# A change to a kernel

A Trainium2 kernel in raw Bass. Each change is traced through the code before it is run; then its result is given, and at the end why.

## The inputs

From the reference program:

~~~python
D_MODEL = 1024
BATCH = 1
SEQ = 512
DEPTH = 1
D_MIX = D_MODEL
D_ATT = D_MIX // 2
D_HYENA = D_MIX - D_ATT
DIFF_HEAD_DIM = 64
V_HEAD_DIM = 2 * DIFF_HEAD_DIM
N_DIFF_HEADS = D_ATT // V_HEAD_DIM
N_HYENA_GROUPS = 8
HYENA_GROUP_DIM = D_HYENA // N_HYENA_GROUPS
D_IN = 3 * D_ATT + 3 * D_HYENA
HYENA_SHORT_CONV = 3
HYENA_EMB_DIM = 33
HYENA_FILTER_ORDER = 64
HYENA_DECAY_TARGET = 1e-2
HYENA_FAST_DECAY = 0.3
HYENA_SLOW_DECAY = 1.5
D_FF = 2816
REL_BUCKETS = 32
REL_MAX_DIST = 128
Q_BLOCK = 128
RMS_EPS = 1e-6
kernel_name = "hymba_diffattn_hyena_macaron_encoder"
F32 = jnp.float32
_drawn_inputs = setup_inputs
def setup_inputs(seed: int = 0) -> dict:
    key = jax.random.key(seed)
    ks = iter(jax.random.split(key, 48))
    def nrm(shape, scale):
        return jax.random.normal(next(ks), shape, F32) * scale
    def gain(shape):
        return 1.0 + nrm(shape, 0.02)
    D, L, FO, E = D_MODEL, DEPTH, HYENA_FILTER_ORDER, HYENA_EMB_DIM
    return {
        "x": nrm((BATCH, SEQ, D), 1.0),
        "rel_bias": nrm((REL_BUCKETS, N_DIFF_HEADS), 0.2),
        "ffn1_norm": gain((L, D)),
        "ffn1_w_gate": nrm((L, D, D_FF), D ** -0.5),
        "ffn1_w_up": nrm((L, D, D_FF), D ** -0.5),
        "ffn1_w_down": nrm((L, D_FF, D), D_FF ** -0.5),
        "mix_norm": gain((L, D)),
        "w_in": nrm((L, D, D_IN), D ** -0.5),
        "lambda_q1": nrm((L, DIFF_HEAD_DIM), 0.1),
        "lambda_k1": nrm((L, DIFF_HEAD_DIM), 0.1),
        "lambda_q2": nrm((L, DIFF_HEAD_DIM), 0.1),
        "lambda_k2": nrm((L, DIFF_HEAD_DIM), 0.1),
        "diff_subln": gain((L, V_HEAD_DIM)),
        "hy_conv_w": nrm((L, HYENA_SHORT_CONV, 3 * D_HYENA), HYENA_SHORT_CONV ** -0.5),
        "hy_conv_b": nrm((L, 3 * D_HYENA), 0.02),
        "hy_f_w1": nrm((L, E, FO), E ** -0.5),
        "hy_f_b1": nrm((L, FO), 0.02),
        "hy_f_w2": nrm((L, FO, FO), FO ** -0.5),
        "hy_f_b2": nrm((L, FO), 0.02),
        "hy_f_w3": nrm((L, FO, FO), FO ** -0.5),
        "hy_f_b3": nrm((L, FO), 0.02),
        "hy_f_w4": nrm((L, FO, 2 * D_HYENA), FO ** -0.5),
        "hy_f_freq": gain((L, FO)),
        "hy_bias": nrm((L, D_HYENA), 1.0),
        "hy_out_norm": gain((L, D_HYENA)),
        "w_out": nrm((L, D_MIX, D), D_MIX ** -0.5),
        "ffn2_norm": gain((L, D)),
        "ffn2_w_gate": nrm((L, D, D_FF), D ** -0.5),
        "ffn2_w_up": nrm((L, D, D_FF), D ** -0.5),
        "ffn2_w_down": nrm((L, D_FF, D), D_FF ** -0.5),
        "final_norm": gain((D,)),
    }
def setup_inputs(seed=0):
    import zlib
    import numpy as np
    out = dict(_drawn_inputs(seed))
    spreads = {}
    factors = {'ffn1_norm': 4.617,
     'lambda_k1': 8.0,
     'lambda_q2': 8.0,
     'diff_subln': 7.276,
     'hy_conv_b': 2.856,
     'hy_f_b1': 3.487,
     'hy_f_b2': 3.319,
     'hy_f_b3': 2.706,
     'hy_f_freq': 5.004,
     'hy_out_norm': 5.692,
     'ffn2_norm': 8.0,
     'final_norm': 2.777}
    for name, (base, spread) in spreads.items():
        noise = np.random.default_rng([zlib.crc32(name.encode()), seed]).standard_normal(out[name].shape)
        drawn = base * np.exp(spread * noise) if base else spread * noise
        out[name] = __import__('jax').numpy.asarray(drawn.astype(out[name].dtype))
    for name, factor in factors.items():
        out[name] = (out[name] * factor).astype(out[name].dtype)
    return out
~~~

## The kernel

This version passes the check below. Parts that the changes do not touch are left out, as marked.

~~~python
from contextlib import ExitStack
import math
import numpy as np
import concourse.bass as bass
from concourse import mybir
F32 = mybir.dt.float32
F32R = mybir.dt.float32r
ALU = mybir.AluOpType
ACT = mybir.ActivationFunctionType
AX = mybir.AxisListType
P = 128
D = 1024
S = 512
FF = 2816
KD = D // P
NF = FF // P
NT = S // P
HEADS = 4
DK = 64
# ... lines 20 to 29 left out
RAW = 4
SPLIT = 2
# ... lines 32 to 35 left out
N_OUT = N_MIX + 6 * HEADS
N_FF2 = N_OUT + KD
# ... lines 38 to 44 stand in the diff
SEQ += [(m, h) for h in range(HEADS) for m in ((0, 1, 2, 3) if h < 3 else (0, 1, 3, 2))]
TILE_OF = {mg: n for n, mg in enumerate(SEQ)}
TAPPED = [n for n, (m, g) in enumerate(SEQ) if m >= 3]
FQ = S // 2
FORWARD_BANKS = (4, 5, 6, 7)
INV_BANKS = (4, 5, 1, 4)
# ... lines 51 to 56 left out
COLS = {}
# ... lines 58 to 67 left out
def build(nc, a, out):
    ctx = ExitStack()
    with ctx:
        def sem(name):
            return ctx.enter_context(nc.semaphore(name))
# ... lines 73 to 75 left out
        def place(name, shape, dt=F32, at=None):
            size = 4 * int(np.prod(shape[1:]))
            if at is None:
                line = LINE if size >= 512 else 32
                at = base + (top[0] - base + line - 1) // line * line
                top[0] = at + size
            t = nc.alloc_sbuf_tensor_at(name, shape, dt, offset=at)
            return t, at
        resid, resid_at = place("resid", [P, KD, S])
        x_hi, x_hi_at = place("x_hi", [P, KD, S], F32R)
        x_lo, x_lo_at = place("x_lo", [P, KD, S], F32R)
        raw, _ = place("raw", [P, RAW, 8, P])
        w_hi, _ = place("w_hi", [P, SPLIT, 8, P], F32R)
        w_lo, _ = place("w_lo", [P, SPLIT, 8, P], F32R)
        ident, _ = place("ident", [P, P])
        ones, _ = place("ones", [P, P])
        halves, _ = place("halves", [P, P])
        cols, _ = place("cols", [P, NCOLS])
        eps, _ = place("eps", [P, 1])
        rinv, _ = place("rinv", [P, S])
        ssq, _ = place("ssq", [P, S])
        lam_in, lam_in_at = place("lam_in", [P, 4, DK])
        lam, _ = place("lam", [P, 8])
        mix_r, _ = place("mix_r", [P, 48])
        soft, _ = place("soft", [P, 8])
        x_r, _ = place("x_r", [P, 16])
        k_hi, k_hi_at = place("k_hi", [P, S], F32R)
        cos_t, _ = place("cos_t", [P, NT, FQ])
        sin_t, _ = place("sin_t", [P, NT, FQ])
        cos_u, _ = place("cos_u", [P, 2, FQ])
        sin_u, _ = place("sin_u", [P, 2, FQ])
        cos_i, _ = place("cos_i", [P, 2, FQ + 1])
        sin_i, _ = place("sin_i", [P, 2, FQ])
# ... lines 109 to 111 left out
        mlp_k, _ = place("mlp_k", [P, S])
        _, vec_at = place("vec_room", [P, 2, S])
        hid_at = top[0]
        h_hi, _ = place("h_hi", [P, NF, S], F32R)
        h_lo, _ = place("h_lo", [P, NF, S], F32R)
# ... lines 117 to 122 left out
        bias, bias_at = place("bias", [P, 2, bias_w])
        q_t, q_t_at = place("q_t", [P, S])
        k_t, k_t_at = place("k_t", [P, S])
        v_t, _ = place("v_t", [P, S])
        v_nat, _ = place("v_nat", [P, NT, P])
# ... lines 128 to 130 left out
        zpad, _ = place("zpad", [P, 3, 520])
        x0c, _ = place("x0c", [P, NG, S])
        vx, _ = place("vx", [P, NG, S])
        vx_nat, vx_nat_at = place("vx_nat", [P, NT, S])
        q_hi, _ = place("q_hi", [P, S], F32R)
        assert top[0] <= end
        q_lo, _ = place("q_lo", [P, S], F32R, at=q_t_at)
        k_lo, _ = place("k_lo", [P, S], F32R, at=k_t_at)
        sq, _ = place("sq", [P, 2, S], at=silu_at)
        logit, _ = place("logit", [P, 2, S], at=silu_at)
        prob, _ = place("prob", [P, 2, S], at=tmp2_at)
        conv, _ = place("conv", [P, 2, S], at=vec_at)
        vec, _ = place("vec", [HEADS, 2 * S], at=vec_at)
        decay, _ = place("decay", [P, NT, S], at=attn_at)
        w4, _ = place("w4", [P, D_HY], at=att_o_at)
        w4_back, _ = place("w4_back", [P, D_HY], at=att_o_at + 4 * S)
        bias_row, _ = place("bias_row", [1, D_HY], at=att_o_at + 8 * S)
        end_u, _ = place("end_u", [1, FQ], at=att_o_at + 12 * S)
        ksig, _ = place("ksig", [P, 4, S], at=attn_t_at)
        kern_p, _ = place("kern_p", [P, NT, S], at=resid_at)
        kern_q, _ = place("kern_q", [P, NT, S], at=resid_at + 4 * NT * S)
        sig0, _ = place("sig0", [P, 4, S], at=hsum_at)
        sig1, _ = place("sig1", [P, 4, S], at=vx_nat_at)
        prod, _ = place("prod", [P, 4, S], at=hdiff_at)
# ... lines 155 to 161 stand in the diff
        w2, _ = place("w2", [FO, FO], at=lam_in_at + 4 * FO)
        w3, _ = place("w3", [FO, 2 * FO], at=lam_in_at + 8 * FO)
        rel, _ = place("rel", [BUCKETS, HEADS], at=late_at + 4 * (4 * S + FO))
        onehot, _ = place("onehot", [BUCKETS, 2 * S], at=late_at + 4 * 5 * S)
        ma_hi, _ = place("ma_hi", [P, HEADS, S], F32R, at=q_t_at)
        ma_lo, _ = place("ma_lo", [P, HEADS, S], F32R, at=tmp2_at)
        mh_hi, _ = place("mh_hi", [P, NG, S], F32R, at=hdiff_at)
        mh_lo, _ = place("mh_lo", [P, NG, S], F32R, at=vx_nat_at)
        x_fin, _ = place("x_fin", [P, KD, S], at=x_lo_at)
        o_nat, _ = place("o_nat", [P, NT, D], at=x_hi_at)
        rcol, _ = place("rcol", [P, 8], at=silu_at)
        bank = [ctx.enter_context(nc.psum_tensor(f"bank{i}", [P, S], F32)) for i in range(8)]
        vec_dram = nc.dram_tensor("vec_dram", [HEADS, 2 * S], F32, kind="Internal").ap()
# ... lines 175 to 191 stand in the diff
        tok_inv, tok_spread = sem("tok_inv"), sem("tok_spread")
        gate_scaled, gate_act, up_scaled, h_made, h_hi_made, h_split = (
            sem(n) for n in ("gate_scaled", "gate_act", "up_scaled", "h_made", "h_hi_made", "h_split"))
        mlp_sum, mlp_arg, mlp_act, vec_sum, vec_set = (
            sem(n) for n in ("mlp_sum", "mlp_arg", "mlp_act", "vec_sum", "vec_set"))
        lam_dot, lam_exp = sem("lam_dot"), sem("lam_exp")
        w4_set, filt_sum, filt_read, filt_set = sem("w4_set"), sem("filt_sum"), sem("filt_read"), sem("filt_set")
        resid_saved, resid_back = sem("resid_saved"), sem("resid_back")
        qk_hi_made, qk_split = sem("qk_hi_made"), sem("qk_split")
        proj_read, score_sum, logit_set, prob_set, attn_set, r0_set = (
            sem(n) for n in ("proj_read", "score_sum", "logit_set", "prob_set", "attn_set", "r0_set"))
        v_turned, v_set, attn_turned, attn_t_set, pv_sum, att_sq, att_o_set = (
            sem(n) for n in ("v_turned", "v_set", "attn_turned", "attn_t_set", "pv_sum", "att_sq", "att_o_set"))
        tap_set, vx_set, vx_turned, vx_nat_set = (
            sem(n) for n in ("tap_set", "vx_set", "vx_turned", "vx_nat_set"))
# ... lines 207 to 210 left out
        hy_sq, hy_col_sum, hy_root, hy_inv, hy_wide, hy_spread, hy_scaled, mh_hi_made, mh_split = (
            sem(n) for n in ("hy_sq", "hy_col_sum", "hy_root", "hy_inv", "hy_wide", "hy_spread", "hy_scaled",
                             "mh_hi_made", "mh_split"))
        att_col_sum, att_mean, att_root, att_inv, att_spread, att_scaled, ma_hi_made, ma_split, out_sum = (
            sem(n) for n in ("att_col_sum", "att_mean", "att_root", "att_inv", "att_spread", "att_scaled",
                             "ma_hi_made", "ma_split", "out_sum"))
        fin_set, fin_turned, col_sum, col_root, rcol_set, out_even, out_odd = (
            sem(n) for n in ("fin_set", "fin_turned", "col_sum", "col_root", "rcol_set", "out_even", "out_odd"))
        dve_chain = sem("dve_chain")
        def wait(eng, s, count):
            if not (isinstance(count, int) and count <= 0):
                eng.wait_ge(s, count)
        def number(n0, stride=0, i=0):
            return n0 + i * stride if stride else n0
        def col(name, k=0):
# ... lines 226 to 231 stand in the diff
        block = ctx.enter_context(nc.Block())
        @block.sync
        def _(sp):
            def load(src, kb, n0, stride=0, i=0):
                slot = n0 % RAW
                wait(sp, w_split, number(n0 - RAW + 1, stride, i))
                dst = raw[:, slot, 0:kb, :]
                if src.shape[1] != kb:
                    dst = dst.rearrange("p (k j) c -> p k (j c)", j=2)
                sp.dma_start(dst, src).then_inc(raw_landed[slot], 16)
            def others():
                sp.dma_start(z_t[:], a["c_z"]).then_inc(mlp_landed, 16)
                sp.dma_start(lam_in[:].rearrange("p k d -> p (k d)"), a["lambdas"].to_broadcast([P, 4 * DK])).then_inc(lam_landed, 16)
                sp.dma_start(rel[:], a["rel_bias"]).then_inc(late_landed, 16)
                sp.dma_start(onehot[:], a["c_onehot"]).then_inc(late_landed, 16)
                sp.dma_start(cos_t[:], a["c_cos"].rearrange("(t p) f -> p t f", p=P)).then_inc(dft_landed, 16)
                sp.dma_start(sin_t[:], a["c_sin"].rearrange("(t p) f -> p t f", p=P)).then_inc(dft_landed, 16)
                sp.dma_start(cos_u[:], a["c_cos_u"].rearrange("(t p) f -> p t f", p=P)).then_inc(dft_landed, 16)
                sp.dma_start(sin_u[:], a["c_sin_u"].rearrange("(t p) f -> p t f", p=P)).then_inc(dft_landed, 16)
                sp.dma_start(cos_i[:], a["c_cos_i"].rearrange("(t p) f -> p t f", p=P)).then_inc(dft_landed, 16)
                sp.dma_start(sin_i[:], a["c_sin_i"].rearrange("(t p) f -> p t f", p=P)).then_inc(dft_landed, 16)
            def mlp_weights():
                sp.wait_ge(lam_dot, 2)
                for dst, name in ((w1[:], "hy_f_w1"), (w2[:], "hy_f_w2"), (w3[:, 0:FO], "hy_f_w3"), (w3[:, FO:P], "hy_f_w3")):
                    sp.dma_start(dst, a[name][0]).then_inc(mlp_landed, 16)
            def gate_up(wg, wu, n_first):
                g, u = (w.rearrange("f p k c -> (f p) k c") for w in (wg, wu))
                def body(i):
                    for b in range(2):
# ... lines 261 to 280 stand in the diff
                    body(0)
                    body(1)
                with sp.Fori(2, NF // 2) as i:
                    body(i)
            def down(wd, n_first):
                w = wd.rearrange("d p k c -> (d p) k c")
                with sp.Fori(0, 2) as i:
# ... lines 288 to 297 stand in the diff
            mlp_weights()
            down(a["ffn1_w_down"], N_DOWN1)
            w = a["w_in"]
            for n, (m, g) in enumerate(SEQ):
                load(w[NG * m + g], KD, N_MIX + n)
                if n == 3:
                    sp.wait_ge(w_used, N_MIX)
                    sp.dma_start(decay[:], a["c_decay"].rearrange("(t p) c -> p t c", p=P)).then_inc(filt_landed, 16)
                    for half in range(2):
                        rows = slice(half * FO, (half + 1) * FO)
                        sp.dma_start(w4[rows, :], a["hy_f_w4"][0][:, 0:D_HY]).then_inc(filt_landed, 16)
                        sp.dma_start(w4_back[rows, :], a["hy_f_w4"][0][:, D_HY:]).then_inc(filt_landed, 16)
                    sp.dma_start(bias_row[:], a["hy_bias"]).then_inc(filt_landed, 16)
                    sp.dma_start(end_u[:], a["c_end_u"]).then_inc(filt_landed, 16)
# ... lines 312 to 331 left out
        def _(pool):
            nc.gpsimd.memset(ones[:], 1.0).then_inc(consts_set, 1)
            nc.gpsimd.memset(eps[:], EPS).then_inc(consts_set, 1)
# ... lines 335 to 339 left out
            def squares(s):
                wait(pool, ssq_summed, s - 1)
                pool.wait_ge(ssq_added, (KD + 1) * (s - 1) + 1)
                nc.gpsimd.memset(ssq[:], 0.0).then_inc(ssq_added, 1)
                with pool.Fori(0, KD // 2) as i:
                    for b in range(2):
# ... lines 346 to 352 stand in the diff
            pool.wait_ge(vec_stored, 16)
            pool.wait_ge(w_used, N_MIX)
            nc.gpsimd.memset(zpad[:], 0.0).then_inc(pads_set, 1)
            for h in range(HEADS):
                wait(pool, logit_set, 2 * NT * (h - 1))
                toeplitz = bass.AP(vec_dram.tensor, vec_dram.offset + h * 2 * S, [[1, P], [1, bias_w]])
                pool.dma_start(bias[:, h % 2, :], toeplitz).then_inc(bias_landed[h % 2], 16)
            squares(2)
            squares(3)
# ... lines 362 to 368 stand in the diff
                wait(act, w_used, number(n0 - SPLIT + 1, stride, i))
                nc.scalar.copy(w_hi[:, half, 0:kb, :], raw[:, slot, 0:kb, :]).then_inc(w_hi_made, 1)
            def resid_block(s, j, stride=0, i=0, middle=None):
                at = number(j, stride, i)
                def square():
                    act.wait_ge(ssq_added, number((KD + 1) * (s - 1) + j + 1, stride, i))
                    nc.scalar.activation(sq[:, j % 2, :], resid[:, at, :], ACT.Square).then_inc(resid_sq, 1)
# ... lines 376 to 378 left out
                if s < 3:
                    nc.scalar.activation(x_hi[:, at, :], resid[:, at, :], ACT.Copy,
                                         scale=cols[:, bass.ds(at + COLS[GAIN[s]], 1)]).then_inc(x_hi_made, 1)
# ... lines 382 to 384 left out
            def root(s):
                act.wait_ge(ssq_summed, s)
                nc.scalar.activation(x_r[:, 4:8], bank[7][:, 0:NT], ACT.Sqrt, bias=eps[:], scale=1.0 / D).then_inc(root_made, 1)
# ... lines 388 to 391 left out
            def gate_up(ffn, n_first, i, first=False):
                for b in range(2):
                    f0 = NF * ffn + b
                    n = n_first + 2 * b
                    early = first and b == 0
                    head = early and ffn == 0
# ... lines 398 to 415 stand in the diff
            def down(s, i, last=False, sines=False):
                for j in range(4):
# ... lines 418 to 421 left out
                            mlp_sin((4 * i + j) // 2 - 1)
                    resid_block(s, j, 4, i, middle=(lambda: split(8, N_MIX + 1)) if (s, i, j) == (1, 1, 3) else None)
# ... lines 424 to 453 stand in the diff
            with act.Fori(1, NF // 2) as i:
# ... lines 455 to 457 left out
            def exps(h, qb):
                for c in range(2):
                    n = 2 * (NT * h + qb) + c
                    act.wait_ge(logit_set, n + 1)
                    wait(act, attn_set, NT * h + qb)
                    at = 16 + 2 * (NT * h + qb) + c
                    nc.scalar.activation(prob[:, c, :], logit[:, c, :], ACT.Exp, bias=stat[:, c:c + 1],
                                         scale=-1.0, accum_out=stat[:, at:at + 1]).then_inc(prob_set, 1)
            def tap(n):
# ... lines 467 to 470 left out
                dst = x0c[:, g, :] if m == 3 else conv[:, m - 4, :]
                nc.scalar.activation(dst, zpad[:, m - 3, 1:S + 1], ACT.Identity, bias=col("conv_b", 4 * (m - 3) + g),
                                     scale=col("conv_w", 12 + 4 * (m - 3) + g)).then_inc(tap_set, 1)
# ... lines 474 to 480 left out
            def qk_high(h, m):
                hi, src = ((q_hi, q_t), (k_hi, k_t))[m]
# ... lines 483 to 514 left out
            def att_roots(part):
                h0, h1 = ATT_ROOTS[part]
                act.wait_ge(att_mean, h1)
                nc.scalar.activation(stat[:, 80 + NT * h0:80 + NT * h1], stat[:, 64 + NT * h0:64 + NT * h1], ACT.Sqrt,
                                     bias=eps[:], scale=1.0 / P).then_inc(att_root, 1)
# ... lines 520 to 643 left out
        def _(dve):
# ... lines 645 to 649 left out
            def split(kb, n0, stride=0, i=0):
                slot, half = n0 % RAW, n0 % SPLIT
                dve.wait_ge(w_hi_made, number(n0 + 1, stride, i))
                nc.vector.tensor_tensor(w_lo[:, half, 0:kb, :], raw[:, slot, 0:kb, :],
                                        w_hi[:, half, 0:kb, :].bitcast(F32), ALU.subtract).then_inc(w_split, 1)
            def resid_add(s, j, stride=0, i=0):
                at = number(j, stride, i)
                per = PER_BLOCK[s]
                if s == 2:
                    if j % 2 == 0:
                        dve.wait_ge(out_sum, j // 2 + 1)
                    else:
                        dve.wait_ge(w_used, N_OUT + OUT_TILES.index((0, j // 2)) + 1)
                    dve.wait_ge(resid_back, 16)
                    acc = bank[OUT_BANKS[j // 2][j % 2]][:]
                else:
                    dve.wait_ge(w_used, number(N_STAGE[s] + per * (j + 1), per * stride, i))
                    acc = bank[4 + j % 2][:]
                if s == 2:
                    ins = nc.vector.tensor_tensor(resid[:, at, :], resid[:, at, :], acc, ALU.add)
                else:
                    ins = nc.vector.scalar_tensor_tensor(resid[:, at, :], acc, 0.5, resid[:, at, :], ALU.mult, ALU.add)
                ins.then_inc(resid_set, 1)
            def x_low(j):
# ... lines 674 to 684 stand in the diff
            def x_rinv():
                dve.wait_ge(x_spread, 1)
                nc.vector.tensor_copy(rinv[:], bank[7][:]).then_inc(rinv_made, 1)
                dve.wait_ge(rinv_made, 1)
            def resid_split(s, j, stride=0, i=0):
                at = number(j, stride, i)
                dve.wait_ge(x_hi_made, number(KD * s + j + 1, stride, i))
                nc.vector.scalar_tensor_tensor(x_lo[:, at, :], resid[:, at, :], cols[:, bass.ds(at + COLS[GAIN[s]], 1)],
                                               x_hi[:, at, :].bitcast(F32), ALU.mult, ALU.subtract).then_inc(x_split, 1)
            def invert(s):
                dve.wait_ge(root_made, s)
                nc.vector.reciprocal(x_r[:, 8:12], x_r[:, 4:8]).then_inc(tok_inv, 1)
# ... lines 697 to 700 left out
            def mlp_argument(k):
# ... lines 702 to 711 left out
                def turns():
                    link(nc.vector.tensor_scalar(turns_of, turns_of, ROUND, None, ALU.subtract))
# ... lines 714 to 720 left out
            def gate_up(ffn, n_first, i, first=False):
                for b in range(2):
                    f0 = NF * ffn + b
                    n = n_first + 2 * b
                    early = first and b == 0
                    head = early and ffn == 0
# ... lines 727 to 735 stand in the diff
                        invert(2 * ffn)
# ... lines 737 to 743 stand in the diff
                    if early and not head:
                        split(8, n + 3, 4, i)
# ... lines 746 to 750 left out
                    nc.vector.tensor_tensor(h_lo[:, at, :], bank[2 + b][:], h_hi[:, at, :].bitcast(F32),
                                            ALU.subtract).then_inc(h_split, 1)
            def down(s, i, last=False, arguments=False):
                for j in range(4):
# ... lines 755 to 764 left out
                    else:
                        at = number(j, 4, i)
# ... lines 767 to 781 stand in the diff
                gate_up(0, N_FF1, i, first=i == 0)
            for k in range(2):
                dve.wait_ge(vec_sum, k + 1)
                nc.vector.tensor_scalar(vec[:, k * S:(k + 1) * S], bank[4 + k][0:HEADS, :], DK ** 0.5, None,
                                        ALU.mult).then_inc(vec_set, 1)
            dve.wait_ge(lam_landed, 16)
            for k in range(2):
                nc.vector.tensor_tensor_reduce(lam_in[:, 2 * k, :], lam_in[:, 2 * k, :], lam_in[:, 2 * k + 1, :], 1.0, 0.0,
                                               ALU.mult, ALU.add, lam[:, k:k + 1]).then_inc(lam_dot, 1)
# ... lines 791 to 798 left out
            def project(n):
# ... lines 800 to 802 left out
                dst = (q_t, k_t, v_t)[m][:] if m < 3 else zpad[:, m - 3, 1:S + 1]
                if m == 0:
                    src, r = (x.rearrange("p (t q) -> p t q", t=NT) for x in (src, r))
                    dst = back_to_front(dst)
                nc.vector.tensor_tensor(dst, src, r, ALU.mult).then_inc(proj_read, 1)
            def split_qk(h, m):
                dve.wait_ge(qk_hi_made, 2 * h + m + 1)
                lo, src, hi = ((q_lo, q_t, q_hi), (k_lo, k_t, k_hi))[m]
                nc.vector.tensor_tensor(lo[:], src[:], hi[:].bitcast(F32), ALU.subtract).then_inc(qk_split, 1)
            def filters(t):
# ... lines 813 to 818 left out
                else:
                    nc.vector.tensor_tensor(hsum[:, 0, :], total, decay[:, 0, :], ALU.mult).then_inc(filt_read, 1)
                    dve.wait_ge(filt_read, 1)
                    first = hsum[0:1, 0, :]
# ... lines 823 to 828 left out
            def taps(n):
                m, g = SEQ[n]
                dst = x0c[:, g, :] if m == 3 else conv[:, m - 4, :]
# ... lines 832 to 864 left out
            def kernel_spectrum(k):
# ... lines 866 to 868 left out
                dst = kern_p if k < 2 else kern_q
# ... lines 870 to 1137 left out
        def _(pe):
            def tile(dst, operand, n0, stride=0, i=0, first=True, last=True, ready=None, between=None):
                half = n0 % SPLIT
                pe.wait_ge(w_split, number(n0 + 1, stride, i))
                kb = len(operand)
                for k, (hi, lo) in enumerate(operand):
                    if ready:
                        pe.wait_ge(ready[0], ready[1] + k + 1)
                    nc.tensor.matmul(dst, w_hi[:, half, k, :], hi, start=first and k == 0, stop=False)
                    nc.tensor.matmul(dst, w_hi[:, half, k, :], lo, start=False, stop=False)
                    ins = nc.tensor.matmul(dst, w_lo[:, half, k, :], hi, start=False, stop=last and k == kb - 1)
                    if between and k in between:
                        between[k]()
                ins.then_inc(w_used, 1)
            x_ops = [(x_hi[:, k, :], x_lo[:, k, :]) for k in range(KD)]
            h_ops = [(h_hi[:, k, :], h_lo[:, k, :]) for k in range(NF)]
            def sum_squares(s):
                pe.wait_ge(ssq_added, (KD + 1) * s + 1)
                for t in range(NT):
                    ins = nc.tensor.matmul(bank[7][:, t:t + 1], ssq[:, t * P:(t + 1) * P], ones[:, 0:1], start=True, stop=True)
                ins.then_inc(ssq_summed, 1)
            def spread_tokens(s):
                pe.wait_ge(tok_inv, s)
                for t in range(NT):
                    ins = nc.tensor.transpose(bank[7][:, t * P:(t + 1) * P], x_r[:, 8 + t:9 + t].to_broadcast([P, P]), ident[:])
                ins.then_inc(tok_spread, 1)
            def gate_up(ffn, n_first, i, first=False):
                for b in range(2):
                    f0 = NF * ffn + b
                    n = n_first + 2 * b
# ... lines 1168 to 1175 stand in the diff
                    if first and b == 0:
                        sum_squares(2 * ffn)
                    wait(pe, h_split, number(f0 - 1, 2, i))
                    tile(bank[2 + b][:], x_ops, n + 1, 4, i,
                         between={KD // 2: lambda: spread_tokens(2 * ffn)} if first and b == 0 else None)
            def down(s, i, first=False, mlps=False):
                for j in range(4):
                    if mlps and 4 * i + j in (1, 3, 5):
                        mlp((4 * i + j) // 2)
                    wait(pe, resid_set, number(KD * (s - 1) + j - 1, 4, i))
                    for c, (k0, kb) in enumerate(CHUNKS):
                        tile(bank[4 + j % 2][:], h_ops[k0:k0 + kb], N_STAGE[s] + 3 * j + c, 12, i,
                             first=c == 0, last=c == 2,
                             ready=(h_split, NF * (s // 2) + k0) if first and j == 0 else None)
            def mlp(k):
                src = z_t[:] if k == 0 else act3[0:FO, :]
                if k == 0:
# ... lines 1193 to 1207 stand in the diff
                for t in range(NT):
                    ins = nc.tensor.transpose(bank[7][:, t * P:(t + 1) * P], x_r[:, 8 + t:9 + t].to_broadcast([P, P]), ident[:])
                ins.then_inc(x_spread, 1)
            pe.wait_ge(consts_set, 1)
# ... lines 1212 to 1219 stand in the diff
            for k in range(2):
                nc.tensor.matmul(bank[4 + k][0:HEADS, :], rel[:], onehot[:, k * S:(k + 1) * S],
# ... lines 1222 to 1224 left out
            pe.wait_ge(vec_set, 2)
            down(1, 0, first=True, mlps=True)
            down(1, 1, mlps=True)
            def project(n, between=None):
                wait(pe, proj_read, n - 1)
                if n == 23:
                    pe.wait_ge(long_read, 3)
                tile(bank[n % 2][:], x_ops, N_MIX + n, ready=(x_split, KD) if n == 0 else None, between=between)
            def scores(h, qb):
                for c in range(2):
                    wait(pe, logit_set, 2 * (NT * h + qb) + c - 1)
                    part, block = slice(DK * c, DK * (c + 1)), slice(qb * P, (qb + 1) * P)
# ... lines 1237 to 1277 left out
            def forward(f):
                pe.wait_ge(vx_nat_set, NG)
                wait(pe, spec_read, f)
                for k, table in enumerate((cos_u, cos_u, sin_u, sin_u)):
                    part = slice(f * P, (f + 1) * P)
# ... lines 1283 to 1330 left out
            def inverse(g):
# ... lines 1332 to 1336 left out
                dst, part = bank[INV_BANKS[g]], slice(g * P, (g + 1) * P)
# ... lines 1338 to 1370 left out
            def out_half(n, jj):
                part, pair = OUT_TILES[n]
# ... lines 1373 to 1382 left out
                hi, lo = ((ma_hi, ma_lo), (mh_hi, mh_lo))[part]
                half = n % SPLIT
                dst = bank[OUT_BANKS[pair][jj]][:]
# ... lines 1386 to 1397 left out
            def first_out(between):
# ... lines 1399 to 1401 left out
                for k in range(4):
                    pe.wait_ge(mh_split, k + 1)
                    for jj in range(2):
                        dst = bank[OUT_BANKS[0][jj]][:]
# ... lines 1406 to 1521 left out
def constants():
# ... lines 1523 to 1541 left out
    hi, lo = math.log(1e-2) / 0.3, math.log(1e-2) / 1.5
    deltas = np.linspace(lo, hi, D_HY, dtype=np.float32)
# ... lines 1544 to 1553 left out
    onehot = np.zeros((BUCKETS, 2 * S))
    onehot[bucket, np.arange(2 * S - 1)] = 1.0
    return {"c_ident": f32(np.eye(P)), "c_z": f32(z.T), "c_cos": f32(cos), "c_sin": f32(sin), "c_cos_u": f32(cos_u), "c_sin_u": f32(sin_u), "c_end_u": f32(end_u),
            "c_cos_i": f32(cos_i), "c_sin_i": f32(sin_i),
            "c_decay": f32(decay), "c_onehot": f32(onehot)}
_INS = ["x", "rel_bias", "hy_f_w1", "hy_f_w2", "hy_f_w3", "hy_f_w4", "hy_bias", "w_out"]
_TILED = ["ffn1_w_gate", "ffn1_w_up", "ffn1_w_down", "w_in", "ffn2_w_gate", "ffn2_w_up", "ffn2_w_down"]
def layouts(inputs):
    get = lambda name: np.asarray(inputs[name])
    columns = np.zeros((P, NCOLS), dtype=np.float32)
    for name, key in (("ffn1_norm", "ffn1_norm"), ("mix_norm", "mix_norm"), ("ffn2_norm", "ffn2_norm"), ("final_norm", "final_norm"),
# ... lines 1565 to 1567 left out
    for n, key in enumerate(("hy_f_b1", "hy_f_b2", "hy_f_b3", "hy_f_freq")):
        columns[:, COLS["mlp"] + n] = np.tile(get(key).reshape(FO), 2)
    lambdas = np.concatenate([get(name).reshape(1, DK) for name in ("lambda_q1", "lambda_k1", "lambda_q2", "lambda_k2")], axis=1)
    made = {"x_t": get("x")[0].T, "columns": columns, "lambdas": lambdas}
# ... lines 1572 to 1589 left out
~~~

## The check

Each version is built for the chip and then run in the instruction-level simulator with its race detector on. The run must end, and the outputs must be finite and agree with the reference within bounds. A version can fail by a data race, a semaphore race, a deadlock, NaN or inf, wrong values, a read of memory that it has not written, or a refusal by the build. The simulator fills memory that was never written with NaN and refuses most reads of bytes that still belong to an earlier tile. The race detector takes semaphore waits and drains, with what follows from them, as order. Queue order serves between TensorE's matmuls and transposes, except in the row-tile case below; on another engine it does not order a compute instruction's write after an earlier compute instruction's read, whatever the distance. It also counts as data races, when nothing orders them, two engines on one PSUM bank and 32-partition quadrant, reads included; two matmuls from different row tiles of one tiling mode into one bank and quadrant; and two Pool instructions in which different Q7 cores both read or both write the same 16 partitions, the cores being counted from each operand's start partition. A wait on an engine's compute instruction covers its earlier compute instructions. Most reads of SBUF or PSUM bytes last written under another tensor's name are refused, padding included.

## Change 1, to the kernel above

~~~diff
--- before.py
+++ after.py
@@ -38,7 +38,8 @@
 N_DOWN2 = N_FF2 + 2 * NF
 N_END = N_DOWN2 + 3 * KD
 assert all(n % RAW == 0 for n in (N_DOWN1, N_MIX, N_OUT, N_FF2, N_DOWN2, N_END))
-WARM = 10
+WARM = 16
+PIECES = ((0, 2), (2, 4), (4, 8))
 OUT_TILES = [(1, 0), (1, 1), (1, 2), (1, 3), (0, 0), (0, 1), (0, 2), (0, 3)]
 OUT_BANKS = [(0, 1), (2, 3), (4, 5), (6, 7)]
 SEQ = [(4, 0), (5, 0), (4, 1), (5, 1), (4, 2), (5, 2), (4, 3), (5, 3)]
@@ -155,7 +156,9 @@
         hy_o, _ = place("hy_o", [P, NG, S], at=hsum_at)
         squares_h, _ = place("squares_h", [P, NG, S], at=hdiff_at)
         stat, _ = place("stat", [P, 256], at=lam_in_at)
-        x_nat, _ = place("x_nat", [P, NT, D], at=hid_at)
+        sq8, _ = place("sq8", [P, KD, S], at=hid_at)
+        w_hi2, _ = place("w_hi2", [P, 2, 8, P], F32R, at=hid_at + 4 * KD * S)
+        w_lo2, _ = place("w_lo2", [P, 2, 8, P], F32R, at=hid_at + 4 * (KD * S + 2 * 8 * P))
         late_at = hid_at + 4 * (2 * NF - 7) * S
         z_t, _ = place("z_t", [EMB, S], at=k_hi_at)
         w1, _ = place("w1", [EMB, FO], at=lam_in_at)
@@ -175,17 +178,17 @@
         resid_dram = nc.dram_tensor("resid_dram", [P, KD, S], F32, kind="Internal").ap()
         raw_landed = [sem(f"raw_landed{i}") for i in range(RAW)]
         w_hi_made, w_split, w_used = sem("w_hi_made"), sem("w_split"), sem("w_used")
-        early_landed = [sem(f"early_landed{n}") for n in range(2)]
+        early_landed = [sem(f"early_landed{n}") for n in range(4)]
         early_hi, early_split = sem("early_hi"), sem("early_split")
         x_landed = [sem(f"x_landed{k}") for k in range(KD)]
-        tokens_landed = [sem(f"tokens_landed{t}") for t in range(NT)]
         ident_landed, cols_landed, mlp_landed, lam_landed, dft_landed, late_landed, filt_landed = (
             sem(n) for n in ("ident_landed", "cols_landed", "mlp_landed", "lam_landed",
                              "dft_landed", "late_landed", "filt_landed"))
         vec_stored, stored = sem("vec_stored"), sem("stored")
         bias_landed = [sem(f"bias_landed{i}") for i in range(2)]
         consts_set, halves_zero, pads_set = sem("consts_set"), sem("halves_zero"), sem("pads_set")
-        x_sq, x_root, x_inv, x_spread = (sem(n) for n in ("x_sq", "x_root", "x_inv", "x_spread"))
+        x_sq, x_added, x_summed, x_root, x_inv, x_spread = (
+            sem(n) for n in ("x_sq", "x_added", "x_summed", "x_root", "x_inv", "x_spread"))
         resid_set, resid_sq, ssq_added, x_hi_made, x_split = (
             sem(n) for n in ("resid_set", "resid_sq", "ssq_added", "x_hi_made", "x_split"))
         ssq_summed, root_made, rinv_made = sem("ssq_summed"), sem("root_made"), sem("rinv_made")
@@ -226,6 +229,10 @@
             return cols[:, COLS[name] + k:COLS[name] + k + 1]
         def back_to_front(ap):
             return bass.AP(ap.tensor, ap.offset + P - 1, [ap.ap[0], [P, NT], [-1, P]])
+        def piece(eng, w, n, part):
+            k0, k1 = PIECES[part]
+            eng.dma_start(raw[:, n, k0:k1, :], w[0:P, k0:k1, :]).then_inc(
+                raw_landed[n] if part == 2 else early_landed[2 * part + n], 16)
         GAIN = ["ffn1_norm", "mix_norm", "ffn2_norm", "final_norm"]
         N_STAGE = [0, N_DOWN1, N_OUT, N_DOWN2]
         PER_BLOCK = [0, 3, 1, 3]
@@ -261,20 +268,20 @@
                         load(g[bass.ds((i * 2 + b) * P, P), :, :], KD, n_first + 2 * b, 4, i)
                         load(u[bass.ds((i * 2 + b) * P, P), :, :], KD, n_first + 2 * b + 1, 4, i)
                 if n_first == N_FF1:
+                    piece(sp, g, 0, 0)
                     x_block(0)
-                    first_half(g, 0)
-                    first_half(u, 1)
-                    x_block(2)
-                    x_block(3)
-                    second_half(g, 0)
-                    second_half(u, 1)
+                    x_block(1)
+                    piece(sp, g, 0, 1)
+                    piece(sp, u, 1, 1)
+                    for j in range(2, 4):
+                        x_block(j)
+                    piece(sp, g, 0, 2)
+                    piece(sp, u, 1, 2)
                     for j in range(4, KD):
                         x_block(j)
                     load(g[P:2 * P, :, :], KD, 2)
                     load(u[P:2 * P, :, :], KD, 3)
                     sp.dma_start(ident[:], a["c_ident"]).then_inc(ident_landed, 16)
-                    for t in range(NT):
-                        sp.dma_start(x_nat[:, t, :], a["x"][0][t * P:(t + 1) * P, :]).then_inc(tokens_landed[t], 16)
                     body(1)
                     others()
                 else:
@@ -288,10 +295,6 @@
                     for j in range(4):
                         for c, (k0, kb) in enumerate(CHUNKS):
                             load(w[bass.ds((i * 4 + j) * P, P), k0:k0 + kb, :], kb, n_first + 3 * j + c, 12, i)
-            def first_half(w, n):
-                sp.dma_start(raw[:, n, 0:KD // 2, :], w[0:P, 0:KD // 2, :]).then_inc(early_landed[n], 16)
-            def second_half(w, n):
-                sp.dma_start(raw[:, n, KD // 2:, :], w[0:P, KD // 2:, :]).then_inc(raw_landed[n], 16)
             def x_block(j):
                 sp.dma_start(resid[:, j, :], a["x_t"][j * P:(j + 1) * P, :]).then_inc(x_landed[j], 16)
             gate_up(a["ffn1_w_gate"], a["ffn1_w_up"], N_FF1)
@@ -346,7 +349,6 @@
                         pool.wait_ge(resid_sq, number(KD * (s - 1) + b + 1, 2, i))
                         pool.wait_ge(ssq_added, number((KD + 1) * (s - 1) + b + 2, 2, i))
                         nc.gpsimd.tensor_tensor(ssq[:], ssq[:], sq[:, b, :], ALU.add).then_inc(ssq_added, 1)
-            nc.gpsimd.memset(ssq[:], 0.0).then_inc(ssq_added, 1)
             pool.wait_ge(vec_set, 2)
             pool.dma_start(vec_dram, vec[:]).then_inc(vec_stored, 16)
             squares(1)
@@ -362,7 +364,7 @@
         @block.scalar
         def _(act):
             act.dma_start(cols[:], a["columns"]).then_inc(cols_landed, 16)
-            act.dma_start(resid[:, 1, :], a["x_t"][P:2 * P, :]).then_inc(x_landed[1], 16)
+            piece(act, a["ffn1_w_up"].rearrange("f p k c -> (f p) k c"), 1, 0)
             def split(kb, n0, stride=0, i=0):
                 slot, half = n0 % RAW, n0 % SPLIT
                 act.wait_ge(raw_landed[slot], number(16 * (n0 // RAW + 1), 16 * stride // RAW, i))
@@ -398,18 +400,20 @@
                     if not (first and b == 1) and not head:
                         split(8, n + 1, 4, i)
                     if head:
-                        split(8, 2)
-                        split(8, 3)
-                        x_squares()
+                        early_split(2)
+                        x_squares(0, 4)
+                        early_split(3)
+                        x_squares(4, 8)
                         x_roots()
                         nc.scalar.activation(x_r[:, 13:14], eps[:], ACT.Silu)
+                        split(8, 4)
                     elif early:
                         root(2 * ffn)
                         split(8, n + 2, 4, i)
                     act.wait_ge(gate_scaled, number(f0 + 1, 2, i))
                     wait(act, h_made, number(f0 - 1, 2, i))
                     nc.scalar.activation(silu[:, b, :], bank[b][:], ACT.Silu).then_inc(gate_act, 1)
-                    if not head:
+                    if not (first and ffn == 0):
                         split(8, n + (3 if early else 2), 4, i)
                     act.wait_ge(h_made, number(f0 + 1, 2, i))
                     nc.scalar.copy(h_hi[:, number(b, 2, i), :], bank[2 + b][:]).then_inc(h_hi_made, 1)
@@ -424,30 +428,32 @@
             def x_high(j):
                 act.wait_ge(x_landed[j], 16)
                 nc.scalar.activation(x_hi[:, j, :], resid[:, j, :], ACT.Copy, scale=col("ffn1_norm", j)).then_inc(x_hi_made, 1)
-            def half_split(n, second):
-                act.wait_ge(raw_landed[n] if second else early_landed[n], 16)
-                part = slice(KD // 2 * second, KD // 2 * (second + 1))
-                nc.scalar.copy(w_hi[:, n, part, :], raw[:, n, part, :]).then_inc(w_hi_made if second else early_hi, 1)
-            def x_squares():
-                for t in range(NT):
-                    act.wait_ge(tokens_landed[t], 16)
-                    wait(act, x_sq, t)
-                    nc.scalar.activation(sq[:].rearrange("p b s -> p (b s)"), x_nat[:, t, :], ACT.Square,
-                                         accum_out=x_r[:, t:t + 1]).then_inc(x_sq, 1)
+            def piece_split(n, part):
+                k0, k1 = PIECES[part]
+                act.wait_ge(raw_landed[n] if part == 2 else early_landed[2 * part + n], 16)
+                nc.scalar.copy(w_hi[:, n, k0:k1, :], raw[:, n, k0:k1, :]).then_inc(w_hi_made if part == 2 else early_hi, 1)
+            def early_split(n):
+                act.wait_ge(raw_landed[n], 16)
+                nc.scalar.copy(w_hi2[:, n - 2, :, :], raw[:, n, :, :]).then_inc(w_hi_made, 1)
+            def x_squares(j0, j1):
+                for j in range(j0, j1):
+                    nc.scalar.activation(sq8[:, j, :], resid[:, j, :], ACT.Square).then_inc(x_sq, 1)
             def x_roots():
-                act.wait_ge(x_sq, NT)
-                nc.scalar.activation(x_r[:, 4:8], x_r[:, 0:4], ACT.Sqrt, bias=eps[:], scale=1.0 / D).then_inc(x_root, 1)
+                act.wait_ge(x_summed, 1)
+                nc.scalar.activation(x_r[:, 4:8], bank[7][:, 0:NT], ACT.Sqrt, bias=eps[:], scale=1.0 / D).then_inc(x_root, 1)
             act.wait_ge(consts_set, 4)
             nc.scalar.activation(x_r[:, 12:13], eps[:], ACT.Sqrt)
-            half_split(0, 0)
+            piece_split(0, 0)
             act.wait_ge(cols_landed, 16)
             x_high(0)
-            half_split(1, 0)
+            piece_split(1, 0)
             x_high(1)
+            piece_split(0, 1)
+            piece_split(1, 1)
             x_high(2)
             x_high(3)
-            half_split(0, 1)
-            half_split(1, 1)
+            piece_split(0, 2)
+            piece_split(1, 2)
             for j in range(4, KD):
                 x_high(j)
             gate_up(0, N_FF1, 0, first=True)
@@ -674,11 +680,24 @@
                 dve.wait_ge(x_hi_made, j + 1)
                 nc.vector.scalar_tensor_tensor(x_lo[:, j, :], resid[:, j, :], col("ffn1_norm", j),
                                                x_hi[:, j, :].bitcast(F32), ALU.mult, ALU.subtract).then_inc(x_split, 1)
-            def half_split(n, second):
-                part = slice(KD // 2 * second, KD // 2 * (second + 1))
-                dve.wait_ge(w_hi_made if second else early_hi, n + 1)
-                nc.vector.tensor_tensor(w_lo[:, n, part, :], raw[:, n, part, :], w_hi[:, n, part, :].bitcast(F32),
-                                        ALU.subtract).then_inc(w_split if second else early_split, 1)
+            def piece_split(n, part):
+                k0, k1 = PIECES[part]
+                if part == 2:
+                    dve.wait_ge(w_hi_made, n + 1)
+                else:
+                    dve.wait_ge(early_hi, 2 * part + n + 1)
+                nc.vector.tensor_tensor(w_lo[:, n, k0:k1, :], raw[:, n, k0:k1, :], w_hi[:, n, k0:k1, :].bitcast(F32),
+                                        ALU.subtract).then_inc(w_split if part == 2 else early_split, 1)
+            def later_split(n):
+                dve.wait_ge(w_hi_made, n + 1)
+                nc.vector.tensor_tensor(w_lo2[:, n - 2, :, :], raw[:, n, :, :], w_hi2[:, n - 2, :, :].bitcast(F32),
+                                        ALU.subtract).then_inc(w_split, 1)
+            def x_sums(j0, j1):
+                for j in range(j0, j1):
+                    dve.wait_ge(x_sq, j + 1)
+                    if j > 1:
+                        dve.wait_ge(x_added, j - 1)
+                    nc.vector.tensor_tensor(ssq[:], sq8[:, 0, :] if j == 1 else ssq[:], sq8[:, j, :], ALU.add).then_inc(x_added, 1)
             def x_inverse():
                 dve.wait_ge(x_root, 1)
                 nc.vector.reciprocal(x_r[:, 8:12], x_r[:, 4:8]).then_inc(x_inv, 1)
@@ -727,9 +746,12 @@
                     if not (first and b == 1) and not head:
                         split(8, n + 1, 4, i)
                     if head:
-                        split(8, 2)
-                        split(8, 3)
+                        later_split(2)
+                        x_sums(1, 4)
+                        later_split(3)
+                        x_sums(4, 8)
                         x_inverse()
+                        split(8, 4)
                         x_rinv()
                     elif early:
                         split(8, n + 2, 4, i)
@@ -737,7 +759,7 @@
                         widen_rinv(2 * ffn)
                     dve.wait_ge(w_used, number(n + 1, 4, i))
                     nc.vector.tensor_tensor(bank[b][:], bank[b][:], rinv[:], ALU.mult).then_inc(gate_scaled, 1)
-                    if not early:
+                    if not early and not (first and ffn == 0):
                         split(8, n + 2, 4, i)
                     dve.wait_ge(w_used, number(n + 2, 4, i))
                     nc.vector.tensor_tensor(bank[2 + b][:], bank[2 + b][:], rinv[:], ALU.mult).then_inc(up_scaled, 1)
@@ -767,15 +789,17 @@
                         dve.wait_ge(resid_set, number(KD * (s - 1) + j + 1, 4, i))
                         nc.vector.tensor_scalar(x_fin[:, at, :], resid[:, at, :],
                                                 cols[:, bass.ds(at + COLS["final_norm"], 1)], None, ALU.mult).then_inc(fin_set, 1)
-            half_split(0, 0)
+            piece_split(0, 0)
             dve.wait_ge(cols_landed, 16)
             x_low(0)
-            half_split(1, 0)
+            piece_split(1, 0)
             x_low(1)
+            piece_split(0, 1)
+            piece_split(1, 1)
             x_low(2)
             x_low(3)
-            half_split(0, 1)
-            half_split(1, 1)
+            piece_split(0, 2)
+            piece_split(1, 2)
             for j in range(4, KD):
                 x_low(j)
             for i in range(4):
@@ -1168,8 +1192,9 @@
                     if first and ffn == 0:
                         if b == 0:
                             continue
-                        tile(bank[1][:], x_ops, 2)
-                        tile(bank[3][:], x_ops, 3, between={2: x_spreads})
+                        late_tile(bank[1][:], 2)
+                        x_sum()
+                        late_tile(bank[3][:], 3, between={3: x_spreads})
                         continue
                     wait(pe, gate_act, number(f0 - 1, 2, i))
                     tile(bank[b][:], x_ops, n, 4, i, ready=(x_split, 16 * ffn) if first and b == 0 else None)
@@ -1193,15 +1218,46 @@
                     pe.wait_ge(mlp_landed, 16 * 5)
                 wait(pe, mlp_act, k)
                 nc.tensor.matmul(bank[6][0:P if k == 2 else FO, :], (w1, w2, w3)[k][:], src, start=True, stop=True).then_inc(mlp_sum, 1)
-            def x_part(n, k):
+            def early_ready(n, k):
+                for part, (k0, k1) in enumerate(PIECES):
+                    if k == k0 and part == 2:
+                        pe.wait_ge(w_split, n + 1)
+                    elif k == k0:
+                        pe.wait_ge(early_split, 2 * part + n + 1)
+            def high_ready(n, k):
+                for part, (k0, k1) in enumerate(PIECES):
+                    if k == k0 and part == 2:
+                        pe.wait_ge(w_hi_made, n + 1)
+                    elif k == k0:
+                        pe.wait_ge(early_hi, 2 * part + n + 1)
+            def x_part(k):
+                hi, lo = x_ops[k]
+                pe.wait_ge(x_hi_made, k + 1)
+                for n in range(2):
+                    high_ready(n, k)
+                    nc.tensor.matmul(bank[2 * n][:], w_hi[:, n, k, :], hi, start=k == 0, stop=False)
+                for n in range(2):
+                    early_ready(n, k)
+                    nc.tensor.matmul(bank[2 * n][:], w_lo[:, n, k, :], hi, start=False, stop=False)
                 pe.wait_ge(x_split, k + 1)
-                pe.wait_ge(early_split if k < KD // 2 else w_split, n + 1)
-                hi, lo = x_ops[k]
-                nc.tensor.matmul(bank[2 * n][:], w_hi[:, n, k, :], hi, start=k == 0, stop=False)
-                nc.tensor.matmul(bank[2 * n][:], w_hi[:, n, k, :], lo, start=False, stop=False)
-                ins = nc.tensor.matmul(bank[2 * n][:], w_lo[:, n, k, :], hi, start=False, stop=k == KD - 1)
-                if k == KD - 1:
-                    ins.then_inc(w_used, 1)
+                for n in range(2):
+                    ins = nc.tensor.matmul(bank[2 * n][:], w_hi[:, n, k, :], lo, start=False, stop=k == KD - 1)
+                    if k == KD - 1:
+                        ins.then_inc(w_used, 1)
+            def late_tile(dst, n, between=None):
+                pe.wait_ge(w_split, n + 1)
+                for k, (hi, lo) in enumerate(x_ops):
+                    nc.tensor.matmul(dst, w_hi2[:, n - 2, k, :], hi, start=k == 0, stop=False)
+                    nc.tensor.matmul(dst, w_hi2[:, n - 2, k, :], lo, start=False, stop=False)
+                    ins = nc.tensor.matmul(dst, w_lo2[:, n - 2, k, :], hi, start=False, stop=k == KD - 1)
+                    if between and k in between:
+                        between[k]()
+                ins.then_inc(w_used, 1)
+            def x_sum():
+                pe.wait_ge(x_added, KD - 1)
+                for t in range(NT):
+                    ins = nc.tensor.matmul(bank[7][:, t:t + 1], ssq[:, t * P:(t + 1) * P], ones[:, 0:1], start=True, stop=True)
+                ins.then_inc(x_summed, 1)
             def x_spreads():
                 pe.wait_ge(x_inv, 1)
                 pe.wait_ge(ident_landed, 16)
@@ -1212,8 +1268,7 @@
             for _ in range(WARM):
                 nc.tensor.matmul(bank[0][:, 0:P], ones[:], ones[:], start=True, stop=True)
             for k in range(KD):
-                for n in range(2):
-                    x_part(n, k)
+                x_part(k)
             for i in range(4):
                 gate_up(0, N_FF1, i, first=i == 0)
             pe.wait_ge(late_landed, 32)
~~~

### Trace

1. Hunks in order.
- WARM goes to 16, and PIECES is added.
- x_nat is replaced by sq8, w_hi2 and w_lo2 over hid_at.
- There are four early_landed semaphores, tokens_landed is gone, and x_added and x_summed are new.
- `piece` helper is added in build scope.
- SP: tile 0 and 1 are loaded in pieces, and the x_nat loads are removed.
- Pool: the initial `nc.gpsimd.memset(ssq[:], 0.0).then_inc(ssq_added, 1)` is removed.
- ACT: piece (1,0) is issued there. The head uses early_split, x_squares over sq8, roots from bank 7, and split 4.
- DVE: piece_split, later_split and x_sums into ssq.
- PE: x_part is reordered; late_tile, x_sum into bank 7, and x_spreads at k=3.

2. Space. sq8 is 8·512·4 = 16384 bytes at hid_at. w_hi2 is 8192 bytes at +16384 and w_lo2 is 8192 bytes at +24576, ending at +32768. h_hi spans 22·2048 = 45056 bytes, so all three lie inside h_hi. late_at is 37·2048 = 75776, beyond them.

3. Do h_hi writes hit live data? h_hi block 0 lies on sq8[0]. ACT writes it after `act.wait_ge(h_made, ...)`, and the DVE work behind h_made follows x_sums and x_rinv in its program, with x_added waited on by PE before x_summed, x_root and x_inv. Block 8 lies on w_hi2 and is written in trip i=4, after w_used values far above 4. Both are ordered.

4. Loads. Piece semaphores: part 0 gives indices 0 and 1, part 1 gives 2 and 3, each raised once by 16. Part 2 raises raw_landed[n] to 16. Tile 4 raises raw_landed[0] to 32, and `split(8, 4)` waits for 16·(4//4+1) = 32. Its load waits w_split >= 1, after every piece of tile 0 has been split. x_landed 0 to 7 are each issued once; block 1 has moved from ACT to SP.

5. Piece counts. ACT makes (0,0), (1,0), (0,1), (1,1), so early_hi runs 1 to 4. The thresholds `2 * part + n + 1` are 1, 2, 3, 4. DVE raises early_split in that order. Part 2 gives w_hi_made and w_split 1, then 2. PE asks for exactly these at k = 0, 2 and 4. The ACT function named early_split shadows the semaphore only inside ACT's function; the printed ACT code uses early_hi instead.

6. x_part. Banks 0 and 2 each open with start at k=0. Later matmuls accumulate, the last w_hi·lo at k=7 carries stop, and w_used becomes 1, then 2. WARM writes bank 0 before that on the same queue, which serves for TensorE.

7. Can the head deadlock? ACT: copy of tile 2, squares 0-3, copy of tile 3, squares 4-7. DVE: split 2 (w_split 3), sums 1-3, split 3 (w_split 4), sums 4-7. x_sums j=1 waits x_sq 2; j=2 waits x_added 1; j=7 waits x_added 6 and leaves 7 = KD-1. PE runs late_tile 2 (w_used 3), then x_sum waits x_added 7 and raises x_summed. ACT takes the root and copies tile 4 once w_used >= 3, which holds. DVE inverts, then splits tile 4 on w_hi_made 5. PE at k=3 of tile 3 waits x_inv 1 and raises x_spread. No cycle.

8. Later splits. In i=0, b=1 both ACT and DVE skip their former tile-4 split. In i=1 they take 5, 6, 7, 8. The sequence has neither a gap nor a repeat. w_lo half 0 for tile 4 is ordered after tile 0 by ACT's w_used wait behind w_hi_made.

9. Bank 7. x_sum writes columns 0-3 with start each time. Clearing bits leaves data intact, as the Trainium skill's PSUM page states, and nothing accumulates. ACT reads after x_summed, the transposes follow x_inv, and the DVE copy follows x_spread. All are ordered.

10. ssq ownership. DVE now writes ssq first and PE reads it. Pool's memset inside squares(1) comes after vec_set 2, which DVE raises later than the head, with x_summed already met. No race there.

11. What did the removed memset also supply? It raised ssq_added from 0 to 1. squares(1) begins `wait(pool, ssq_summed, s - 1)`, a no-op for 0, then `pool.wait_ge(ssq_added, (KD + 1) * (s - 1) + 1)` = 9·0+1 = 1. Only after that does its own memset raise the semaphore. x_sums raises x_added, not ssq_added, and no threshold was rebased.

12. Could another increment give that 1? Pool lines 335 to 339 are left out, and so are parts of ACT and DVE. Counts in the passing code answer it. With base 1, the inner memset makes 2 and add 0 makes 3. ACT's square for j=2 reuses sq[0] and waits `j + 1` = 3, exactly add 0. After eight adds the count is 10, and sum_squares(1)-style thresholds `(KD + 1) * s + 1` give 10. Add b=0 waits 2, exactly the inner memset. If a hidden increment existed besides the removed one, the base would be 2: add 0 would not wait for the memset and ACT could overwrite sq[0] unread, which are races. So the removed memset was the sole source of the base, and hidden lines unchanged by the diff cannot replace it.

13. Consequence. ssq_added stays 0. Pool stops before the memset in squares(1). On ACT, resid_block(1, 0) waits `ssq_added` >= 1 for its square, so resid_sq never rises either. Neither side can raise the semaphore. Stage-1 squares, ssq_summed, the roots for the mixer, zpad and the bias loads behind Pool's queue all stall.

14. Ranking. The opening path through ffn1 gate/up shows no race, unwritten read or illegal operand: sq8, w_hi2 and w_lo2 are written under their own names before their reads, and DVE, ACT and PE may all use the memories named. The forecast is therefore a certain hang at the first feed-forward's down stage, on every schedule, from the wait for ssq_added 1 whose only increment was deleted.

Verdict before the run: it deadlocks (chance of passing: 4 in 100).

### Result

The version deadlocked.

~~~text
DeadlockException: Deadlock detected!
simulate(): machine quiescent with 45 timeline(s) still parked — deadlock:
  core 0 I-1778: parked on SemWait { wait: SyncWait { sync_type: semaphore, id: 144, ant_name: Some("x_hi_made"), wait_mode: sem_ge_imm, wait_value: Some(9), wait_reg: None }, receive_overhead_ns: 7 }
  core 0 I-3441: parked on SemWait { wait: SyncWait { sync_type: semaphore, id: 105, ant_name: Some("w_split"), wait_mode: sem_ge_imm, wait_value: Some(49), wait_reg: None }, receive_overhead_ns: 29 }
~~~

## Trying a fix

Steps 11 to 13 found this: `ssq_added` never reaches 1. `resid_split(1, 0)` then waits for `x_hi_made` 9, and `down` tile 48 waits for `w_split` 49. The repair must supply that increment, with the memset ordered after PE's `x_sum` reads of `ssq`.

~~~diff
--- before.py
+++ after.py
@@ -350,4 +350,6 @@
                         pool.wait_ge(ssq_added, number((KD + 1) * (s - 1) + b + 2, 2, i))
                         nc.gpsimd.tensor_tensor(ssq[:], ssq[:], sq[:, b, :], ALU.add).then_inc(ssq_added, 1)
+            pool.wait_ge(x_summed, 1)
+            nc.gpsimd.memset(ssq[:], 0.0).then_inc(ssq_added, 1)
             pool.wait_ge(vec_set, 2)
             pool.dma_start(vec_dram, vec[:]).then_inc(vec_stored, 16)
~~~

The memset restores base 1, so every later `ssq_added` threshold fits again. `x_summed` follows all four PE reads of `ssq`, and PE waited for `x_added` 7, so Pool's write is ordered after DVE's sums too. PE raises `x_summed` without needing Pool beyond `consts_set`, so no cycle arises. No space changes. The remaining risk is a fault in stages that the deadlock kept from running, or in a left-out line. Chance of passing: 89 in 100.

The patched version passed the check.

The pass confirms that the missing first increment of `ssq_added` was the fault and that no second fault stood behind it in the simulator; the patched version was not run on a chip. The patch cures the hang and keeps the new head. Pool now also waits for `x_summed`, which a memset of the shared buffer `ssq` needs at this place. Putting the memset after `pool.wait_ge(vec_set, 2)` is another place that the printed order supports, with no added wait.

## Why change 1 failed

The deciding rule comes from the code: a wait whose only increment stands behind it is never met. Before the change, Pool's opening memset carried that increment in front of the wait, and no other engine used `ssq` that early, so it needed no wait of its own. A chip would hang too; the Trainium skill's page on debugging hangs lists unsatisfiable semaphore waits as a cause (not run).

The trace in hindsight. Step 11 decided it. Step 12 ruled out a hidden replacement by counting, which rests on inference, since Pool, ACT and DVE lines are left out; the deadlock, and the pass once one increment was put back, bear it out. Step 3 leans on `h_made` lines that are not fully printed. The patched version keeps the head's new order, so the run found nothing against steps 4 to 10.

To carry over. When a change removes an instruction because its data is no longer needed, list the semaphore increments it carried and recount every threshold on that semaphore. If the increment is restored later, check that its write is also ordered after the buffer's new users.
